# A change to a kernel

A Trainium2 kernel in raw Bass. Each change is traced through the code before it is run; then its result is given, and at the end why.

## The inputs

From the reference program:

~~~python
D_MODEL = 1024
BATCH = 1
SEQ = 256
DEPTH = 2
SSM_GROUP = 16
SSM_GROUPS = 32
SSM_WIDTH = SSM_GROUP * SSM_GROUPS
SSM_STATE = 64
N_HEADS = 8
HEAD_DIM = 64
V_DIM = 2 * HEAD_DIM
QK_WIDTH = N_HEADS * 2 * HEAD_DIM
ATTN_WIDTH = N_HEADS * V_DIM
Q_BLOCK = 128
ROPE_THETA = 10000.0
IN_COLS = SSM_WIDTH + 2 * QK_WIDTH + ATTN_WIDTH + 2 * D_MODEL
SPLITS = [SSM_WIDTH,
          SSM_WIDTH + QK_WIDTH,
          SSM_WIDTH + 2 * QK_WIDTH,
          SSM_WIDTH + 2 * QK_WIDTH + ATTN_WIDTH,
          SSM_WIDTH + 2 * QK_WIDTH + ATTN_WIDTH + D_MODEL]
D_FF = 2816
N_EXPERTS = 8
TOP_K = 2
N_DENSE = (DEPTH + 1) // 2
N_MOE = DEPTH // 2
EPS = 1e-6
SUBLN_EPS = 1e-5
kernel_name = 'hybrid_s5_diffattn_moe_trunk'
~~~

The reference program's inputs, by name, type and shape:

~~~text
x: float32 [1, 256, 1024]
positions: int32 [1, 256]
mix_norm: float32 [2, 1024]
w_in: float32 [2, 1024, 5632]
ssm_lambda_re: float32 [2, 32, 64]
ssm_lambda_im: float32 [2, 32, 64]
ssm_log_dt: float32 [2, 32]
ssm_b_re: float32 [2, 32, 64, 16]
ssm_b_im: float32 [2, 32, 64, 16]
ssm_c_re: float32 [2, 32, 16, 64]
ssm_c_im: float32 [2, 32, 16, 64]
ssm_d: float32 [2, 32, 16]
w_glu: float32 [2, 512, 512]
b_glu: float32 [2, 512]
lambda_q1: float32 [2, 64]
lambda_k1: float32 [2, 64]
lambda_q2: float32 [2, 64]
lambda_k2: float32 [2, 64]
subln: float32 [2, 128]
w_proj_ssm: float32 [2, 512, 1024]
w_proj_attn: float32 [2, 1024, 1024]
w_out: float32 [2, 1024, 1024]
ffn_norm: float32 [2, 1024]
dense_w_gate: float32 [1, 1024, 2816]
dense_w_up: float32 [1, 1024, 2816]
dense_w_down: float32 [1, 2816, 1024]
router_w: float32 [1, 1024, 8]
moe_w_gate: float32 [1, 8, 1024, 2816]
moe_w_up: float32 [1, 8, 1024, 2816]
moe_w_down: float32 [1, 8, 2816, 1024]
final_norm: float32 [1024]
~~~

## The kernel

This version passes the check below. Parts that the changes do not touch are left out, as marked.

~~~python
import math
from contextlib import ExitStack
import numpy as np
import concourse.bass as bass
from concourse import mybir
F32 = mybir.dt.float32
F32R = mybir.dt.float32r
BF16 = mybir.dt.bfloat16
I32 = mybir.dt.int32
U32 = mybir.dt.uint32
ALU = mybir.AluOpType
ACT = mybir.ActivationFunctionType
AX_X = mybir.AxisListType.X
P = 128
SEQ, D, DEPTH = 256, 1024, 2
NT = SEQ // P
KD = D // P
GROUPS, GCH, STATE = 32, 16, 64
PAIRS = GROUPS * STATE // P
SSM_W = GROUPS * GCH
CT = SSM_W // P
LAGS = 4
BLK = SEQ // LAGS
QUADS = PAIRS // 4
HEADS, HD = 8, 64
SCALE = HD ** -0.5
FF, EXPERTS = 2816, 8
FB = 256
NJ = FF // FB
EPS, SUB_EPS = 1e-6, 1e-5
DOUBLINGS = [1 << n for n in range(6)]
PROLOGUE = 0
NEG = -1.0e30
MAX_ROUNDS = EXPERTS + 3
TWO_PI_HI, TWO_PI_MID = 6.28125, 0.0019350051879882812
TWO_PI_LO = 2 * math.pi - TWO_PI_HI - TWO_PI_MID
ROUND = 12582912.0
PI_IN = 3.1415925
SLOT = 2048
SEG = 33
NRAW, NW, AHEAD = 4, 3, 2
RAW_POS = [i % 4 if i < 24 else (i - 24) % 3 for i in range(SEG)]
RAW_USES = [RAW_POS.count(p) for p in range(NRAW)]
GROUP_BLOCK = 512
BLOCK_COUNT = 18
U_BLOCK, GLU, GA1, PS0, PA0, WO0 = 0, 10, 11, 12, 14, 16
PAIR_OF = [0, 1, 0, 1, 0, 1, 0, 0, 0, 3, 0, 3, 0, 3, 1, 0, 3, 1]
LATE_SLOTS = [(GLU, 0, 1), (GA1, 0, 2), (GA1, 1, 2), (PA0, 0, 2), (PS0, 0, 1), (PS0 + 1, 0, 1), (PA0, 1, 2),
              (PA0 + 1, 0, 2), (PA0 + 1, 1, 2), (WO0, 0, 2), (WO0 + 1, 0, 2), (WO0, 1, 2), (WO0 + 1, 1, 2)]
EVAC_BY_ACT = {0, 5, 6, 7, 8, 9, 10, 11}
ACCA_L = 2 * len(EVAC_BY_ACT)
ACCV_L = 2 * (BLOCK_COUNT - len(EVAC_BY_ACT))
def slot_block(i):
    if i < 20:
        return i // 2, i % 2, 2
    return LATE_SLOTS[i - 20]
BU_AT = {7: 0, 9: 1, 11: 2, 13: 3}
STATES_AT = {s + 1: b for s, b in BU_AT.items()}
# ... lines 59 to 66 stand in the diff
def lam_init(l):
    return 0.8 - 0.6 * math.exp(-0.3 * l)
FFN_SLOTS = [("g", 0), ("u", 0)]
for _j in range(NJ - 1):
    FFN_SLOTS += [("g", _j + 1), ("u", _j + 1), ("d", _j)]
FFN_SLOTS += [("d", NJ - 1)]
FFN_AT = {what: i for i, what in enumerate(FFN_SLOTS)}
NB = 6
ROUND_SLOTS = [(w, 0, h) for w in "gu" for h in range(2)]
ROUND_SLOTS += [("g", 1, 0), ("g", 1, 1), ("u", 1, 0), ("u", 1, 1)]
for _j in range(2, NB - 1):
    ROUND_SLOTS += [("g", _j, 0), ("d", 2 * _j - 4, 0), ("g", _j, 1), ("d", 2 * _j - 3, 0), ("u", _j, 0), ("u", _j, 1)]
ROUND_SLOTS += [("g", NB - 1, 0), ("u", NB - 1, 0)] + [("d", _m, 0) for _m in range(2 * NB - 6, NJ)]
ROUND_AT = {what: i for i, what in enumerate(ROUND_SLOTS)}
LAST_UP = [ROUND_AT["u", j, 1 if j < NB - 1 else 0] for j in range(NB)]
SCATTERS = [(0, 0, 6), (0, 1, 7), (1, 0, 0), (1, 1, 1)]
NR, RAHEAD = 5, 3
LOADED = NR + RAHEAD
ROUND_POS = [i % 5 if i < 25 else (i - 25) % 4 for i in range(SEG)]
ROUND_USES = [ROUND_POS.count(p) for p in range(NR)]
COLUMN_ARRAYS = [
    ("b_glu", DEPTH * CT, lambda a: by_chunk(a["b_glu"][:, SSM_ORDER], CT)),
    ("ssm_d", DEPTH * PAIRS, lambda a: lag_rows(a["ssm_d"])),
    ("lam_re", DEPTH * PAIRS, lambda a: by_chunk(a["ssm_lambda_re"], PAIRS)),
    ("lam_im", DEPTH * PAIRS, lambda a: by_chunk(a["ssm_lambda_im"], PAIRS)),
    ("log_dt", DEPTH * PAIRS, lambda a: np.repeat(a["ssm_log_dt"].reshape(DEPTH, PAIRS, 2).transpose(2, 0, 1), STATE, 0)),
    ("subln", DEPTH, lambda a: a["subln"].transpose(1, 0)),
    ("positions", NT, lambda a: np.ascontiguousarray(a["positions"].reshape(NT, P).transpose(1, 0)).view(np.float32)),
    ("inv_freq", HD // 2, lambda a: np.repeat(inv_freq(), P, 0)),
]
COL_AT = {n: sum(k for _, k, _ in COLUMN_ARRAYS[:i]) for i, (n, _, _) in enumerate(COLUMN_ARRAYS)}
COLUMNS = sum(k for _, k, _ in COLUMN_ARRAYS)
def before_in(pos, i):
    for back in range(i - 1, i - 1 - SEG, -1):
        if pos[back % SEG] == pos[i]:
            return back
def mixer_mid(l, s):
    todo = list(SETUP_MID.get(s, [])) if l == 0 else []
# ... lines 105 to 113 left out
def mixer_tail(l, s):
    todo = list(SETUP_TAIL.get(s, [])) if l == 0 else []
# ... lines 116 to 127 left out
for _l in range(DEPTH):
    TR += [(_l, "h1", g) for g in range(4)]
    for _s in range(SEG):
        for _w, _h in mixer_mid(_l, _s) + mixer_tail(_l, _s):
            if _w in ("wT", "o", "oT", "bT", "tT"):
# ... lines 133 to 144 left out
def trunk(nc, t):
    ctx = ExitStack()
    with ctx:
        here = [(nc.sbuf_base + 63) // 64 * 64]
        def at(name, shape, dt, addr):
            return nc.alloc_sbuf_tensor_at(name, list(shape), dt, offset=addr)
# ... lines 151 to 208 left out
        lamP = sb("lambda_powers", [P, 2, LAGS + 1, DEPTH * PAIRS])
        lamC = lamP[:, :, 1:LAGS + 1, :]
        gP = sb("zoh_powers", [P, 2, LAGS, DEPTH * PAIRS])
        w4 = sb("block_turn", [P, 2, DEPTH * PAIRS])
        m4 = sb("block_mag", [P, DEPTH * PAIRS])
        delta = sb("delta16", [P, GCH])
        U4 = sb("uT_lags", [P, PAIRS, BLK])
        a_q, a_k, a_v = room(8192), room(8192), room(8192)
        a_u, a_yh, a_yl = room(4096), room(4096), room(4096)
        a_tab = room(32768)
        a_rr = room(16384)
        a_att = room(6144)
        qT = at("qT", [P, HEADS, SEQ], F32, a_q)
        kT = at("kT", [P, HEADS, SEQ], F32, a_k)
        v = at("v_tok", [P, NT, D], F32, a_v)
        outsq = [at("square_out0", [P, D], F32, a_q), at("square_out1", [P, D], F32, a_u),
                 at("square_out2", [P, D], F32, a_hT)]
        grow = at("gain_row", [P, D], F32, a_q + 4096)
        xn = at("x_normed", [P, NT, D], F32, a_v)
        uS = at("uT_by_lag", [P, LAGS, CT, BLK], F32, a_u)
        zT = at("zT_by_lag", [P, LAGS, CT, BLK], F32, a_u)
        ySh = at("yS_hi", [P, CT, SEQ], F32R, a_yh)
        ySl = at("yS_lo", [P, CT, SEQ], F32R, a_yl)
        tab = at("s5_turns", [P, 2, PAIRS, BLK], F32, a_tab)
        Bt = at("s5_b_lags", [P, 2, PAIRS, STATE], F32, a_tab + 8192)
        Ere = at("s5_c_re", [P, PAIRS, LAGS + 1, GCH], F32, a_tab + 16384)
        Ein = at("s5_c_nim", [P, PAIRS, LAGS + 1, GCH], F32, a_tab + 21504)
        Tm = at("s5_direct", [P, PAIRS, LAGS, GCH], F32, a_tab + 26624)
        Dd = at("s5_d_diag", [P, PAIRS, GCH], F32, a_tab + 30720)
        gs = at("gate_ssm", [P, NT, D], F32, a_tab)
        ga = at("gate_attn", [P, NT, D], F32, a_tab + 8192)
        yBh = at("yB_hi", [P, KD, SEQ], F32R, a_tab + 16384)
        yBl = at("yB_lo", [P, KD, SEQ], F32R, a_tab + 24576)
        RI = at("s5_r", [P, 2, 4 * BLK], F32, a_rr)
        AB = at("s5_products", [P, 2, 2, 4 * BLK], F32, a_rr + 4096)
        SS = at("s5_states", [P, 2, 2, 4 * BLK], F32, a_rr + 8192)
        dec = at("s5_decay", [P, PAIRS, BLK], F32, a_rr + 12288)
        pw1 = at("setup_tmp1", [P, PAIRS, LAGS, GCH], F32, a_rr)
        pw2 = at("setup_tmp2", [P, PAIRS, LAGS, GCH], F32, a_rr + 4096)
        TS = at("s5_direct_lags", [P, PAIRS, GCH], F32, a_rr + 8192)
        Bl = [at(f"s5_b_powers{l}", [P, 2, PAIRS, LAGS, GCH], F32, (a_q, a_k)[l]) for l in range(DEPTH)]
        ABp = at("first_turn_products", [P, 2, 2, BLK * 4], F32, a_yh)
        gel = at("gelu_tmp", [P, QUADS, 4 * BLK], F32, a_yl)
        gth = at("gelu_tanh", [P, QUADS, 4 * BLK], F32, a_yh)
        glt = at("glu_tanh", [P, CT, SEQ], F32, a_rr)
        ropeA = at("rope_a", [P, 512], F32, a_att)
        ropeB = at("rope_b", [P, 512], F32, a_att + 2048)
        ropeC = at("rope_c", [P, 512], F32, a_att + 4096)
        prob = at("prob", [P, 2, 384], F32, a_att)
        wT = at("attn_wT", [P, 384], F32, a_att + 3072)
        osq = sb("o_square_out", [P, 256])
        osb = at("o_tok", [P, 256], F32, a_att + 4608)
        Braw = at("s5_b_raw", [P, 2, PAIRS, GCH], F32, a_att + 2048)
        act_t = at("act_ff", [P, 2 * SEQ], F32, a_q)
        sg = at("silu_g", [P, 2 * SEQ], F32, a_q + 2048)
        aTh = at("actT_hi", [P, 2, 2, SEQ], F32R, a_u)
        aTl = at("actT_lo", [P, 2, 2, SEQ], F32R, a_yh)
        hsh = at("hsT_hi", [P, KD, P], F32R, a_k)
        hsl = at("hsT_lo", [P, KD, P], F32R, a_k + 4096)
        moe_act = at("eact_tok", [P, 512], F32, a_q)
        moe_sg = at("esilu_g", [P, 512], F32, a_q + 2048)
        bTh = at("eactT_hi", [P, 2, 4, P], F32R, a_hT)
        bTl = at("eactT_lo", [P, 2, 4, P], F32R, a_hT + 4096)
        rawx = at("w_raw_more", [P, 1, SLOT], F32, a_tab + 8192)
        whx = [at("w_hi_more0", [P, 1, SLOT], F32R, a_rr), at("w_hi_more1", [P, 1, SLOT], F32R, a_tab + 16384)]
        wlx = [at("w_lo_more0", [P, 1, SLOT], F32R, a_rr + 8192), at("w_lo_more1", [P, 1, SLOT], F32R, a_tab + 24576)]
        ysh = at("y_slots_hi", [P, D], F32R, a_yh)
        ysl = at("y_slots_lo", [P, D], F32R, a_yl)
        S = at("select", [P, NT, P], F32, a_att)
        ST = at("selectT", [P, SEQ], F32R, a_att + 1024)
        gfin = at("final_gain", [P, D], F32, a_u)
        outt = at("out_tok", [P, NT, D], F32, a_k)
        mp = [a_tab]
        def rt(name, shape, dt=F32):
            a = mp[0]
            mp[0] += size(shape, dt)
            return at(name, shape, dt, a)
        rw = rt("router_w", [P, KD, EXPERTS])
        rwh = rt("router_w_hi", [P, KD, EXPERTS], F32R)
        rwl = rt("router_w_lo", [P, KD, EXPERTS], F32R)
        lgT = rt("logits_by_expert", [P, SEQ])
# ... lines 290 to 304 left out
        Mb = rt("chosen_bf16", [P, NT, 8], BF16)
        belowf = rt("below_f", [P, P])
        ones = rt("ones", [P, P])
        cnt = rt("expert_counts", [P, 8])
        over = rt("over", [P, 8])
        overc = rt("over_cum", [P, 8])
        ohr = rt("over_round", [P, 3, 8])
        prod = rt("over_prod", [P, 3, 1 + 2 * NT, 8])
        picked = rt("over_picked", [P, 3, 1 + 2 * NT])
        placeR = rt("round_place", [P, NT, 12])
        gateR = rt("round_gate", [P, NT, 12])
        eF = rt("round_expert_f", [P, 12])
        eI = rt("round_expert", [P, 12], I32)
        rF = rt("rounds_f", [P, 1])
        rI = rt("rounds", [P, 1], I32)
        iota128 = rt("iota128", [P, P])
        iotai = rt("iota_int", [P, P], I32)
        pcol = rt("place_now", [P, NT])
        gcol = rt("gate_now", [P, NT])
        sp_ = [a_k]
        def su(name, shape, dt=F32):
            a = sp_[0]
            sp_[0] += size(shape, dt)
            return at(name, shape, dt, a)
        posi = cols[:, COL_AT["positions"]:COL_AT["positions"] + NT].bitcast(I32)
        posf = su("positions_f", [P, NT])
        ang = su("angle", [P, NT * 32 + DEPTH * PAIRS])
        angk = su("angle_turns", [P, NT * 32 + DEPTH * PAIRS])
        angr = su("angle_rest", [P, NT * 32 + DEPTH * PAIRS])
        rows_ = su("rows", [P, 4 * DEPTH * HD])
        lamv = rows_[:, 0:4 * DEPTH * HD].rearrange("p (n l d) -> p n l d", n=4, l=DEPTH)
        invf = cols[:, COL_AT["inv_freq"]:COL_AT["inv_freq"] + HD // 2]
        lamp = su("lambda_prod", [P, 2, DEPTH, HD])
        lams = su("lambda_sum", [P, 2, DEPTH])
        lame = su("lambda_exp", [P, 2, DEPTH])
        dtt = su("ssm_dt", [P, DEPTH, PAIRS])
        q1 = su("ssm_q1", [P, DEPTH, PAIRS])
        q2 = su("ssm_q2", [P, DEPTH, PAIRS])
        q3 = su("ssm_q3", [P, DEPTH, PAIRS])
        q4 = su("ssm_q4", [P, DEPTH, PAIRS])
        Craw = at("s5_c_raw", [P, 2, PAIRS, GCH], F32, a_att)
        assert here[0] <= nc.sbuf_usable_end, (here[0], nc.sbuf_usable_end)
        assert mp[0] <= a_tab + 8192 and sp_[0] <= a_k + 8192
        PS = ctx.enter_context(nc.psum_tensor("psum", [P, 8, 512], F32))
        def bank(b):
            return PS[:, b, :]
        s_raw = [sem(f"raw_landed{p}") for p in range(NR)]
        s_hi, s_lo, s_used = sem("w_hi_ready"), sem("w_lo_ready"), sem("w_used")
        s_x0, s_cols, s_c, s_b = sem("x_landed"), sem("columns_landed"), sem("c_landed"), sem("b_landed")
        s_lam = sem("lambda_rows_landed")
        s_gf, s_rw, s_out = sem("final_gain_landed"), sem("router_landed"), sem("out_stored")
        s_pool, s_dve, s_actc = sem("pool_step"), sem("dve_step"), sem("act_step")
        s_const = sem("constants_ready")
        s_q1, s_lams, s_lame = sem("decay_angle_ready"), sem("lambda_sums_ready"), sem("lambda_exp_ready")
        s_ang, s_trig, s_dt = sem("angles_ready"), sem("trig_ready"), sem("dt_ready")
        s_bl, s_e, s_tmz, s_tm = sem("b_powers_ready"), sem("c_powers_ready"), sem("direct_zeroed"), sem("direct_landed")
        s_u4, s_zt = sem("u_lags_landed"), sem("z_landed")
        s_ss, s_rstd, s_xn = sem("norm_sum"), sem("norm_rstd_ready"), sem("x_normed_ready")
        s_gr, s_xf, s_ft = sem("gain_row_landed"), sem("x_summed"), sem("dense_down_written")
        s_tr, s_thi = sem("tr_written"), sem("tr_hi_taken")
        s_trf = [sem("tr_free_even"), sem("tr_free_odd")]
        s_acc, s_accA, s_accV = sem("acc_written"), sem("acc_taken_act"), sem("acc_taken_dve")
        s_rope = sem("roped")
        s_bu, s_buf, s_rot = sem("bu_written"), sem("bu_taken"), sem("turned_back")
        s_yc, s_yv = sem("y_products"), sem("y_taken")
        s_gsq, s_gin, s_gth, s_yg, s_ygh, s_ygl = (sem("gelu_square"), sem("gelu_inner"), sem("gelu_tanh_ready"),
                                                   sem("gelu_ready"), sem("yS_hi_ready"), sem("yS_lo_ready"))
        s_sc, s_nb, s_ex, s_w = sem("scores_written"), sem("exp_bias_ready"), sem("exp_ready"), sem("attn_w_ready")
        s_osq, s_ors, s_on = sem("o_squared"), sem("o_rstd_ready"), sem("o_normed")
        s_m = sem("m_ready")
        s_alo = sem("actT_lo_ready")
        s_gu, s_sg, s_act = sem("gate_up_written"), sem("silu_ready"), sem("act_ready")
        s_lg, s_route = sem("exp_second_ready"), sem("routed")
        s_M = sem("choices_ready")
        s_rwh, s_rwl = sem("router_w_hi_ready"), sem("router_w_lo_ready")
        s_S, s_ysh, s_ysl, s_scat, s_scatv = sem("select_ready"), sem("y_hi_ready"), sem("y_lo_ready"), sem("scattered"), sem("scatter_taken")
        s_fin = sem("out_ready")
        s_one, s_grow = sem("one_row_ready"), sem("first_gain_spread")
        s_w4, s_turn = sem("block_turn_ready"), sem("turns_ready")
        R_TR = len(ROUND_TR)
        TR0 = len(TR)
# ... lines 386 to 416 left out
        def by_block(a):
            return a[:, :, :].rearrange("p c (k j) -> p (c k) j", j=LAGS)
# ... lines 419 to 462 left out
        def dve_split(dve, seg, i, r=None, ahead=False):
            dve.wait_ge(s_hi, nslot(seg, i + (SEG + 1 if ahead else 1), r))
            h, l_ = split_of(seg, i)
            nc.vector.tensor_tensor(l_, raw_of(seg, i), h.bitcast(F32), ALU.subtract).then_inc(s_lo, 1)
        def split_ahead(split, eng, seg, i):
            if i + AHEAD < SEG:
                split(eng, seg, i + AHEAD)
            elif seg < 2:
                split(eng, seg + 1, i + AHEAD - SEG)
# ... lines 472 to 479 left out
            def do(self, ins):
                ins.then_inc(self.s, 1)
                self.n += 1
            def settle(self):
                if self.r is None:
                    self.eng.wait_ge(self.s, self.n)
                else:
                    self.eng.wait_ge(self.s, self.r * self.per + self.n)
        block = ctx.enter_context(nc.Block())
        @block.sync
        def _(sp):
# ... lines 491 to 504 left out
            def load_s5(l):
                sp.dma_start(Braw[:, :, :, :], t["s5_b"][l]).then_inc(s_b, 16)
                sp.dma_start(Craw[:, :, :, :], t["s5_c"][l]).then_inc(s_c, 16)
            def rows(g, q):
                return slice(64 * g + GCH * q, 64 * g + GCH * (q + 1))
            def quad(a, g, d, q):
                return a[rows(g, d), :, :].rearrange("c (t q) k -> c t q k", q=4)[:, :, q, :]
            def u_to_lags(l):
                sp.wait_ge(s_accA, ACCA_L * l + 2)
                for q in range(4):
                    for d in range(LAGS):
                        for g in range(2):
                            sp.dma_start(quad(U4, g, d, q), uS[rows(g, q), LAGS - 1 - d, :, :]).then_inc(s_u4, 16)
            def z_from_lags(l):
                sp.wait_ge(s_yv, QUADS * (l + 1))
                for q in range(4):
                    for j in range(LAGS):
                        for g in range(2):
                            sp.dma_start(zT[rows(g, q), j, :, :], quad(U4, g, j, q)).then_inc(s_zt, 16)
            def shift_direct(l):
                sp.wait_ge(s_tmz, l + 1)
                sp.wait_ge(*freed(TR_AT[l, "tT", 0]))
                for d in range(LAGS):
                    for e in range(d + 1):
                        for g in range(2):
                            sp.dma_start(Tm[rows(g, d), :, LAGS - 1 - d + e, :], TS[rows(g, e), :, :]).then_inc(s_tm, 16)
# ... lines 531 to 572 left out
        def start_turns(own, l, V=nc.vector):
# ... lines 574 to 581 left out
        def double_turns(own, n, V=nc.vector, scratch=None):
# ... lines 583 to 593 left out
            own.do(V.tensor_tensor(T[:, 0], T[:, 0], u, ALU.subtract))
# ... lines 595 to 652 left out
        def _(act):
# ... lines 654 to 682 left out
            def setup_taken(l, w, h):
# ... lines 684 to 686 left out
                if w == "bT":
                    i = nc.scalar.activation(Bt[:, h // 2, 8 * (h % 2):8 * (h % 2) + 8, :].rearrange("p q n -> p (q n)"), b, ACT.Copy)
                else:
                    i = nc.scalar.activation(TS[:, :, :].rearrange("p q n -> p (q n)"), b[:, 0:PAIRS * GCH], ACT.Copy)
                i.then_inc(s_trf[n % 2], 1)
            act_split(act, 0, 0)
            for l in range(DEPTH):
# ... lines 694 to 701 left out
                for s in range(SEG):
                    if s == 2:
                        if l:
                            act.wait_ge(s_zt, 16 * 32)
                        for q in range(2):
                            act.wait_ge(s_acc, 2 * B0 + q + 1)
                            nc.scalar.activation(uS[:, :, 2 * q:2 * q + 2, :].rearrange("p i c k -> p i (c k)"),
                                                 bank(q).rearrange("p (n i) -> p i n", i=LAGS), ACT.Copy).then_inc(s_accA, 1)
# ... lines 710 to 750 left out
                    if s < SEG - 1:
                        split_ahead(act_split, act, seg, s)
                    if l == 0:
                        for w, h in SETUP_TAIL.get(s - 1, []) + SETUP_MID.get(s, []):
# ... lines 755 to 800 left out
                if l == 0:
                    split_ahead(act_split, act, seg, SEG - 1)
                    for j in range(NJ):
                        if j < NJ - 1:
                            split_ahead(act_split, act, 1, FFN_AT["g", j + 1] - AHEAD)
                            split_ahead(act_split, act, 1, FFN_AT["u", j + 1] - AHEAD)
# ... lines 807 to 812 left out
                        split_ahead(act_split, act, 1, FFN_AT["d", j] - AHEAD)
# ... lines 814 to 818 left out
                    split_ahead(act_split, act, 1, SEG - 2)
# ... lines 820 to 865 left out
        def _(dve):
# ... lines 867 to 910 left out
            def constants():
                dve.wait_ge(s_lame, 1)
                dve.wait_ge(s_trig, 3)
                own.do(V.tensor_tensor(nlam[:, :], lame[:, 1], lame[:, 0], ALU.subtract))
# ... lines 915 to 931 left out
                own.do(V.tensor_tensor(f(q4), f(lim), f(lim), ALU.mult))
                own.settle()
                own.do(V.tensor_scalar(f(q1), f(q1), -1.0, None, ALU.add))
                own.do(V.tensor_tensor(f(q3), f(q3), f(q4), ALU.add))
                own.settle()
                own.do(V.reciprocal(f(dtt), f(q3)))
                own.settle()
                own.do(V.tensor_tensor(f(s5fr), f(q1), f(lre), ALU.mult))
                own.do(V.tensor_tensor(f(q4), f(q2), f(lim), ALU.mult))
                own.do(V.tensor_tensor(f(s5fi), f(q2), f(lre), ALU.mult))
                own.do(V.tensor_tensor(f(q3), f(q1), f(lim), ALU.mult))
                own.settle()
                own.do(V.tensor_tensor(f(s5fr), f(s5fr), f(q4), ALU.add))
                own.do(V.tensor_tensor(f(s5fi), f(s5fi), f(q3), ALU.subtract))
                own.settle()
                own.do(V.tensor_tensor(f(s5fr), f(s5fr), f(dtt), ALU.mult))
                own.do(V.tensor_tensor(f(s5fi), f(s5fi), f(dtt), ALU.mult))
                def cmul(o, a, b, t1, t2, t3, t4):
                    own.settle()
                    own.do(V.tensor_tensor(t1, a[0], b[0], ALU.mult))
                    own.do(V.tensor_tensor(t2, a[1], b[1], ALU.mult))
                    own.do(V.tensor_tensor(t3, a[0], b[1], ALU.mult))
                    own.do(V.tensor_tensor(t4, a[1], b[0], ALU.mult))
                    own.settle()
                    own.do(V.tensor_tensor(o[0], t1, t2, ALU.subtract))
                    own.do(V.tensor_tensor(o[1], t3, t4, ALU.add))
                t1, t2, t3, t4 = (flat(a) for a in (q1, q2, q3, q4))
                lam = [(lr[:, d], li[:, d]) for d in range(LAGS + 1)]
                cmul(lam[2], lam[1], lam[1], t1, t2, t3, t4)
                cmul(lam[3], lam[2], lam[1], t1, t2, t3, t4)
                cmul(lam[4], lam[2], lam[2], t1, t2, t3, t4)
                w2 = (flat(dtt), angk[:, 0:DEPTH * PAIRS])
                c1 = (flat(s5c), flat(s5s))
                cmul(w2, c1, c1, t1, t2, t3, t4)
                cmul((w4[:, 0], w4[:, 1]), w2, w2, t1, t2, t3, t4)
                own.do(V.tensor_tensor(m4[:, :], flat(s5m), flat(s5m), ALU.mult))
                own.settle()
# ... lines 969 to 974 stand in the diff
                own.settle()
            def b_powers(l, part):
                if part == 0:
                    dve.wait_ge(s_b, 16 * (l + 1))
                ls = slice(l * PAIRS, (l + 1) * PAIRS)
                full = [P, PAIRS, LAGS, GCH]
                br, bi = (Braw[:, c].rearrange("p q (o n) -> p q o n", o=1).to_broadcast(full) for c in range(2))
                gr, gi = (gP[:, c, :, ls].rearrange("p d (q o) -> p q d o", o=1).to_broadcast(full) for c in range(2))
                x1, x2 = pw1[:, :, :, :], pw2[:, :, :, :]
                if part == 0:
                    own.do(V.tensor_tensor(x1, br, gr, ALU.mult))
                    own.do(V.tensor_tensor(x2, bi, gi, ALU.mult))
                    own.settle()
                    V.tensor_tensor(Bl[l][:, 0], x1, x2, ALU.subtract).then_inc(s_bl, 1)
                    dve.wait_ge(s_bl, 2 * l + 1)
                    return
                own.do(V.tensor_tensor(x1, br, gi, ALU.mult))
                own.do(V.tensor_tensor(x2, bi, gr, ALU.mult))
                own.settle()
                V.tensor_tensor(Bl[l][:, 1], x1, x2, ALU.add).then_inc(s_bl, 1)
                dve.wait_ge(s_bl, 2 * l + 2)
            def c_powers(l, part):
                ls = slice(l * PAIRS, (l + 1) * PAIRS)
                if part == 0:
                    dve.wait_ge(s_c, 16 * (l + 1))
                    if l == 0:
                        own.do(V.tensor_reduce(delta[:, :], ident[:, :].rearrange("p (r c) -> p c r", c=GCH), AX_X, ALU.add))
                    own.do(V.tensor_copy(Ere[:, :, 0, :], Craw[:, 0]))
                    own.do(V.tensor_scalar(Ein[:, :, 0, :], Craw[:, 1], -1.0, None, ALU.mult))
                    own.settle()
                    own.do(V.tensor_tensor(Dd[:, :, :], dlag[:, l, :].rearrange("p (q o) -> p q o", o=1).to_broadcast([P, PAIRS, GCH]),
                                           delta[:, :].rearrange("p (o n) -> p o n", o=1).to_broadcast([P, PAIRS, GCH]), ALU.mult))
                x1, x2 = pw1[:, :, :, :], pw2[:, :, :, :]
                cr, ci = (Craw[:, c].rearrange("p q (o n) -> p q o n", o=1).to_broadcast([P, PAIRS, LAGS, GCH]) for c in range(2))
                pr, pi = (lamC[:, c, :, ls].rearrange("p d (q o) -> p q d o", o=1).to_broadcast([P, PAIRS, LAGS, GCH])
                          for c in range(2))
                if part == 0:
                    own.do(V.tensor_tensor(x1, cr, pr, ALU.mult))
                    own.do(V.tensor_tensor(x2, ci, pi, ALU.mult))
                    own.settle()
                    own.do(V.tensor_tensor(Ere[:, :, 1:LAGS + 1, :], x1, x2, ALU.subtract))
                    own.settle()
                    return
# ... lines 1018 to 1026 stand in the diff
                i = V.scalar_tensor_tensor(dst, src, scale, hi.bitcast(F32), ALU.mult, ALU.subtract)
                if last:
                    i.then_inc(s_trf[n % 2], 1)
            def norm_lo(l, which, g):
                n = TR_AT[l, ("h1", "h2")[which], g]
                q, kh = g // 2, g % 2
                dve.wait_ge(s_thi, thi[0] + ((0, 2, 1, 3).index(g) if (l, which) == (0, 0) else g) + 1)
                at_ = (slice(None), slice(4 * kh, 4 * kh + 4), slice(q * P, (q + 1) * P))
                V.tensor_tensor(hTl[at_], bank(norm_bank(l, which, g)).rearrange("p (k n) -> p k n", n=P), hTh[at_].bitcast(F32),
                                ALU.subtract).then_inc(s_trf[n % 2], 1)
            def norm_tail(l, which):
                norm_lo(l, which, 0)
                norm(2 * l + which, 1, [0])
                norm_lo(l, which, 1)
                norm(2 * l + which, 1, [1])
                for g in (2, 3):
                    norm_lo(l, which, g)
                thi[0] += 4
            def rope(l, b, q):
                blk = BLOCK_COUNT * l + b
                dve.wait_ge(s_acc, 2 * blk + q + 1)
                if b > 1 and q == 0:
                    dve.wait_ge(s_tr, TR_AT[l, "qkT", 2 * (b - 1) + 1] + 1)
                src = bank(2 * PAIR_OF[b] + q).rearrange("p (g h f) -> p g h f", g=8, h=2)
                A = ropeA if q == 0 else ropeC
                Av = A[:, :].rearrange("p (g h f) -> p g h f", g=8, h=2)
                Bv = ropeB[:, :].rearrange("p (g h f) -> p g h f", g=8, h=2)
                cs, sn, ns = cosT[:, q, :], sinT[:, q, :], nsinT[:, q, :]
                bc3 = lambda a: a.rearrange("p (g f) -> p g f", g=1).to_broadcast([P, 8, 32])
                own.do(V.tensor_tensor(Av[:, :, 0, :], src[:, :, 0, :], bc3(cs), ALU.mult))
                own.do(V.tensor_tensor(Av[:, :, 1, :], src[:, :, 1, :], bc3(cs), ALU.mult))
                own.do(V.tensor_tensor(Bv[:, :, 0, :], src[:, :, 1, :], bc3(ns), ALU.mult))
                V.tensor_tensor(Bv[:, :, 1, :], src[:, :, 0, :], bc3(sn), ALU.mult).then_inc(s_accV, 1)
                accv[0] += 1
                dve.wait_ge(s_accV, accv[0])
                own.settle()
                V.tensor_tensor(A[:, :], A[:, :], ropeB[:, :], ALU.add).then_inc(s_rope, 1)
                rp[0] += 1
                dve.wait_ge(s_rope, rp[0])
            accv, rp = [0], [0]
            def states(l, b):
# ... lines 1068 to 1079 left out
                own.do(V.tensor_tensor(RI[:, 1], A[:, 1], B[:, 0], ALU.subtract))
# ... lines 1081 to 1092 left out
                own.do(V.tensor_tensor(SS[:, b % 2, 0], A[:, 0], B[:, 1], ALU.subtract))
# ... lines 1094 to 1114 left out
            dve_split(dve, 0, 0)
            for l in range(DEPTH):
# ... lines 1117 to 1121 left out
                dve_split(dve, seg, 1)
# ... lines 1123 to 1125 left out
                for s in range(SEG):
# ... lines 1127 to 1148 left out
                        i.then_inc(s_w, 1)
                    if kt is not None:
                        dve.wait_ge(s_gsq, QUADS * l + kt + 1)
                        V.scalar_tensor_tensor(gel[:, kt, :], gel[:, kt, :], 1 / 0.044715, yb, ALU.add, ALU.mult).then_inc(s_gin, 1)
                    if 0 <= s - 18 < HEADS:
                        h = s - 18
                        n = TR_AT[l, "oT", h]
                        thi[0] += 1
                        dve.wait_ge(s_thi, thi[0])
                        if h == 0:
                            dve.wait_ge(s_yc, QUADS * (l + 1))
                        lo_of(yBl[:, h, :], bank(4 + n % 2)[:, 0:256], yBh[:, h, :], subg[:, l:l + 1], n)
                    if 0 <= s - 16 < HEADS:
                        h = s - 16
                        n = TR_AT[l, "wT", h]
                        dve.wait_ge(s_tr, n + 1)
                        if h:
                            dve.wait_ge(s_tr, TR_AT[l, "o", h - 1] + 1)
                        V.tensor_copy(wT[:, :], bank(4 + n % 2)[:, 0:384]).then_inc(s_trf[n % 2], 1)
                    if kt is not None:
                        dve.wait_ge(s_gth, QUADS * l + kt + 1)
                        V.scalar_tensor_tensor(U4[:, 4 * kt:4 * kt + 4, :].rearrange("p q k -> p (q k)"), gth[:, kt, :], 1.0, yb,
                                               ALU.add, ALU.mult).then_inc(s_yv, 1)
                    if 0 <= s - 15 < HEADS:
                        h = s - 15
                        dve.wait_ge(s_sc, HEADS * l + h + 1)
                        own.do(V.tensor_reduce(mx[:, 0:2], PS[:, 2:4, 256:384], AX_X, ALU.max))
                        own.do(V.tensor_reduce(mx[:, 2:4], PS[:, 2:4, 0:256], AX_X, ALU.max))
                        own.settle()
                        V.tensor_scalar(nb[:, :], mx[:, :], -SCALE, None, ALU.mult).then_inc(s_nb, 1)
                    if 0 <= s - 17 < HEADS:
                        h = s - 17
                        dve.wait_ge(s_ors, HEADS * l + h + 1)
                        for q in range(NT):
                            i = V.tensor_scalar(osb[:, q * P:(q + 1) * P], osb[:, q * P:(q + 1) * P], ors[:, q:q + 1],
                                                None, ALU.mult)
                        i.then_inc(s_on, 1)
                    if s == Z_LANDED_AT:
# ... lines 1187 to 1202 stand in the diff
                        rope(l, (s - 2) // 2, 0)
                    if s in (5, 7, 9, 11):
                        rope(l, (s - 3) // 2, 1)
                    if s == 23:
                        dve.wait_ge(s_ygh, 2 * (l + 1))
                        V.scalar_tensor_tensor(by_block(ySl), by_lag(zT), 0.25, by_block(ySh).bitcast(F32), ALU.mult,
                                               ALU.subtract).then_inc(s_ygl, 1)
                    if s in (28, 30):
                        for g in (s - 28, s - 27):
                            n = TR_AT[l, "mT", g]
                            thi[0] += 1
                            dve.wait_ge(s_thi, thi[0])
                            lo_of(hTl[:, 2 * g:2 * g + 2, :].rearrange("p k n -> p (k n)"), bank(4 + n % 2),
                                  hTh[:, 2 * g:2 * g + 2, :].rearrange("p k n -> p (k n)"), 0.5, n)
                    if s in (25, 26, 27, 29):
                        out_block(l, {25: PS0, 26: PS0 + 1, 27: PA0, 29: PA0 + 1}[s])
                    if s in (27, 29):
                        cs = slice(0, 512) if s == 27 else slice(512, 1024)
                        dve.wait_ge(s_accV, accv[0])
                        for q in range(NT):
                            i = V.tensor_tensor(gs[:, q, cs], gs[:, q, cs], ga[:, q, cs], ALU.add)
# ... lines 1224 to 1229 stand in the diff
                for b, q in ((WO0, 0), (WO0 + 1, 0), (WO0, 1)):
                    out_block(l, b, [q])
                norm(2 * l + 1, 0)
                out_block(l, WO0 + 1, [1])
                norm_tail(l, 1)
                if l == 0:
                    split_ahead(dve_split, dve, seg, SEG - 1)
                    for j in range(NJ):
                        if j < NJ - 1:
                            split_ahead(dve_split, dve, 1, FFN_AT["g", j + 1] - AHEAD)
                            split_ahead(dve_split, dve, 1, FFN_AT["u", j + 1] - AHEAD)
                        dve.wait_ge(s_sg, j + 1)
                        dve.wait_ge(s_gu, j + 1)
                        if j:
                            dve.wait_ge(s_alo, j)
                        V.tensor_tensor(act_t[:, :], sg[:, :], bank(gate_bank(j) + 1), ALU.mult).then_inc(s_act, 1)
                        split_ahead(dve_split, dve, 1, FFN_AT["d", j] - AHEAD)
                        if j in (1, 2):
                            b_powers(1, j - 1)
                        if j in (3, 4):
                            c_powers(1, j - 3)
                        if j == 4:
                            start_turns(own, 1)
                            own.settle()
                        if 4 <= j < 10:
                            turns(DOUBLINGS[j - 4:j - 3])
                        thi[0] += 1
                        dve.wait_ge(s_thi, thi[0])
                        V.tensor_tensor(aTl[:, j % 2].rearrange("p k n -> p (k n)"), act_t[:, :],
                                        aTh[:, j % 2].rearrange("p k n -> p (k n)").bitcast(F32),
                                        ALU.subtract).then_inc(s_alo, 1)
                    split_ahead(dve_split, dve, 1, SEG - 2)
                    def dense_sum(q, c):
                        dve.wait_ge(s_ft, 2 * q + c + 1)
                        i = V.tensor_tensor(x[:, q, c * 512:(c + 1) * 512], x[:, q, c * 512:(c + 1) * 512],
                                            bank(2 * q + c), ALU.add)
                        if c:
# ... lines 1267 to 1273 left out
            V.tensor_tensor(rwl[:, :, :], rw[:, :, :], rwh[:, :, :].bitcast(F32), ALU.subtract).then_inc(s_rwl, 1)
            dve_split(dve, 3, 0, PROLOGUE)
# ... lines 1276 to 1297 left out
            V.tensor_tensor(ex2[:, :], top[:, :, 1], top[:, :, 0], ALU.subtract).then_inc(s_lg, 1)
# ... lines 1299 to 1361 left out
            def hs_lo(n, g):
                V.tensor_tensor(hsl[:, 4 * g:4 * g + 4, :].rearrange("p k n -> p (k n)"), bank(4 + n % 2),
                                hsh[:, 4 * g:4 * g + 4, :].rearrange("p k n -> p (k n)").bitcast(F32),
                                ALU.subtract).then_inc(s_trf[n % 2], 1)
# ... lines 1366 to 1370 left out
            for i in range(1, RAHEAD):
                dve_split(dve, 3, i, PROLOGUE)
# ... lines 1373 to 1387 left out
            with dve.Fori(0, rounds) as r:
# ... lines 1389 to 1395 left out
                def act_lo(j):
                    t, n = hi_taken(f"act{j}"), block_width(j)
                    V.tensor_tensor(bTl[:, j % 2, 0:n // P].rearrange("p k n -> p (k n)"), bank(4 + t % 2)[:, 0:n],
                                    bTh[:, j % 2, 0:n // P].rearrange("p k n -> p (k n)").bitcast(F32),
                                    ALU.subtract).then_inc(s_trf[t % 2], 1)
                for i in range(SEG):
# ... lines 1402 to 1407 left out
                    round_split(dve_split, dve, i, r)
# ... lines 1409 to 1430 left out
                for c in range(2):
                    dve.wait_ge(s_ysh, r * 2 + (c + 1))
                    V.tensor_tensor(ysl[:, c * 512:(c + 1) * 512], bank(c), ysh[:, c * 512:(c + 1) * 512].bitcast(F32),
                                    ALU.subtract).then_inc(s_ysl, 1)
# ... lines 1435 to 1443 left out
        def _(pe):
# ... lines 1445 to 1472 left out
            def setup(l, w, h):
                b = tr_bank(TR_AT[l, w, h])
                pe.wait_ge(s_bl, 2 * l + (h // 2 + 1 if w == "bT" else 2))
                if w == "tT":
                    pe.wait_ge(s_e, l + 1)
                halves = [slice(64 * g, 64 * g + 64) for g in range(2)]
                if w == "bT":
                    for k in range(8):
                        for r in halves:
                            i = mm(b[r, k * STATE:(k + 1) * STATE],
                                   Bl[l][r, h // 2, 8 * (h % 2) + k, :, :].rearrange("p d n -> p (d n)"), ident[r, r],
                                   start=(k == 0), stop=(k == 7))
                else:
                    for p in range(PAIRS):
                        for c, E in enumerate((Ere, Ein)):
                            for r in halves:
                                mm(b[r, p * GCH:(p + 1) * GCH], Bl[l][r, c, p, :, :].rearrange("p d n -> p (d n)"), E[r, p, 0, :],
                                   start=(p == 0 and c == 0), stop=False)
                    for r in halves:
                        i = mm(b[r, 0:PAIRS * GCH], ident[r, r], Dd[r, :, :].rearrange("p q n -> p (q n)"), start=False, stop=True)
                i.then_inc(s_tr, 1)
            def between(l, todo):
                for what, h in todo:
# ... lines 1496 to 1535 left out
                    elif what in ("bT", "tT"):
                        setup(l, what, h)
                    elif what == "bu":
                        if h == 0:
                            pe.wait_ge(s_u4, 16 * 32 * (l + 1))
                            pe.wait_ge(*freed(TR_AT[l, "bT", 2]))
                            pe.wait_ge(*freed(TR_AT[l, "bT", 3]))
# ... lines 1543 to 1552 left out
                    elif what == "y":
# ... lines 1554 to 1559 left out
                        for k in range(4):
                            p = 4 * h + k
                            S = SS[:, h % 2, :, k * BLK:(k + 1) * BLK]
                            for g in range(2):
# ... lines 1564 to 1566 left out
                                mm(o[:, 1:BLK], Ere[r, p, 1:LAGS + 1, :].rearrange("p d n -> p (d n)"), S[r, 0, 0:BLK - 1], start=False, stop=False)
                                i = mm(o[:, 1:BLK], Ein[r, p, 1:LAGS + 1, :].rearrange("p d n -> p (d n)"), S[r, 1, 0:BLK - 1], start=False, stop=(k == 3))
# ... lines 1569 to 1810 left out
SSM_ORDER = np.arange(SSM_W).reshape(CT, 4, 2, GCH).transpose(0, 2, 1, 3).reshape(-1)
def lag_rows(d):
    rows = np.zeros((2, LAGS, GCH, DEPTH, PAIRS), d.dtype)
    rows[:, 0] = d.reshape(DEPTH, PAIRS, 2, GCH).transpose(2, 3, 0, 1)
# ... lines 1815 to 1849 left out
INPUTS = {
# ... lines 1851 to 1854 left out
    "s5_b": lambda a: np.stack([a[n].reshape(DEPTH, PAIRS, 2, STATE, GCH).transpose(0, 2, 3, 1, 4)
                                .reshape(DEPTH, P, PAIRS, GCH) for n in ("ssm_b_re", "ssm_b_im")], 2),
    "s5_c": lambda a: np.stack([a[n].reshape(DEPTH, PAIRS, 2, GCH, STATE).transpose(0, 2, 4, 1, 3)
                                .reshape(DEPTH, P, PAIRS, GCH) for n in ("ssm_c_re", "ssm_c_im")], 2),
# ... lines 1859 to 1877 left out
~~~

## The check

Each version is built for the chip and then run in the instruction-level simulator with its race detector on. The run must end, and the outputs must be finite and agree with the reference within bounds. A version can fail by a data race, a semaphore race, a deadlock, NaN or inf, wrong values, a read of memory that it has not written, or a refusal by the build. The simulator fills memory that was never written with NaN and refuses most reads of bytes that still belong to an earlier tile.

## Change 1, to the kernel above

~~~diff
--- before.py
+++ after.py
@@ -59,8 +59,8 @@
 Y_AT = {s + 2: b for s, b in BU_AT.items()}
 GELU_AT = {s + 3: b for s, b in BU_AT.items()}
 Z_LANDED_AT = 19
-SETUP_MID = {5: [("bT", 2), ("bT", 3)]}
-SETUP_TAIL = {4: [("bT", 0), ("bT", 1)], 5: [("tT", 0)]}
+SETUP_MID = {6: [("bT", 2), ("bT", 3)]}
+SETUP_TAIL = {5: [("bT", 0), ("bT", 1)], 7: [("tT", 0)]}
 FFN_SETUP = {4: ([("bT", 0), ("bT", 1)], [("bT", 2), ("bT", 3)]), 6: ([("tT", 0)], [])}
 def block_column(b):
     return (b - PS0 if b < PA0 else b - PA0 if b < WO0 else b - WO0) * 512
@@ -969,6 +969,7 @@
                 V.tensor_tensor(m4[:, :], m4[:, :], m4[:, :], ALU.mult).then_inc(s_w4, 1)
                 fr, fi = (flat(a).rearrange("p (o n) -> p o n", o=1).to_broadcast([P, LAGS, DEPTH * PAIRS])
                           for a in (s5fr, s5fi))
+                split_ahead(dve_split, dve, 0, 1)
                 tmp = [a[:, 8 * d:8 * d + 8].rearrange("p q d n -> p (q d n)")[:, 0:LAGS * DEPTH * PAIRS]
                        .rearrange("p (d n) -> p d n", d=LAGS) for d in range(2) for a in (pw1, pw2)]
                 cmul((gP[:, 0], gP[:, 1]), (lr[:, 0:LAGS], li[:, 0:LAGS]), (fr, fi), *tmp)
@@ -1018,9 +1019,9 @@
                 own.do(V.tensor_tensor(x1, cr, pi, ALU.mult))
                 own.do(V.tensor_tensor(x2, ci, pr, ALU.mult))
                 own.settle()
-                own.do(V.tensor_tensor(x1, x1, x2, ALU.add))
-                own.settle()
-                V.tensor_scalar(Ein[:, :, 1:LAGS + 1, :], x1, -1.0, None, ALU.mult).then_inc(s_e, 1)
+                x1, x2 = (a.rearrange("p q d n -> p q (d n)") for a in (x1, x2))
+                V.scalar_tensor_tensor(Ein[:, :, 1:LAGS + 1, :].rearrange("p q d n -> p q (d n)"), x1, -1.0, x2,
+                                       ALU.mult, ALU.subtract).then_inc(s_e, 1)
                 dve.wait_ge(s_e, l + 1)
             thi = [0]
             def lo_of(dst, src, hi, scale, n, last=True):
@@ -1187,16 +1188,12 @@
                         dve.wait_ge(s_ygh, 2 * l + 1)
                         V.scalar_tensor_tensor(by_block(ySl), by_lag(zT), 0.5, by_block(ySh).bitcast(F32),
                                                ALU.mult, ALU.subtract).then_inc(s_ygl, 1)
-                    if l == 0 and s < 5:
+                    if l == 0 and s in (0, 2, 3, 4):
                         split_ahead(dve_split, dve, seg, s)
                     if l == 0 and s == 0:
                         constants()
-                    if l == 0 and s == 1:
-                        b_powers(0, 0)
-                    if l == 0 and s == 2:
-                        b_powers(0, 1)
                     if l == 0 and s in (2, 3):
-                        c_powers(0, s - 2)
+                        b_powers(0, s - 2)
                     if s in STATES_AT:
                         states(l, STATES_AT[s])
                     if s in (4, 6, 8, 10):
@@ -1224,6 +1221,9 @@
                         i.then_inc(s_m, 1)
                     if s < SEG - 1 and (l or s >= 5):
                         split_ahead(dve_split, dve, seg, s)
+                    if l == 0 and s == 5:
+                        c_powers(0, 0)
+                        c_powers(0, 1)
                     if s == 21:
                         dve.wait_ge(s_accA, ACCA_L * l + 2 * sum(1 for k in range(GLU + 1) if k in EVAC_BY_ACT))
                         V.scalar_tensor_tensor(by_lag(zT), by_block(glt), 1.0, by_lag(zT), ALU.add, ALU.mult).then_inc(s_yg, 1)
~~~

### Trace

1. The hunks, in the order of the diff.
 - Tables: `bT` 2 and 3 go from mid 5 to mid 6, `bT` 0 and 1 from tail 4 to tail 5, `tT` 0 from tail 5 to tail 7. Touched: transpose banks, `s_tr`, `s_trf`, `Bl[0]`, `Bt`, `TS`.
 - `constants()`: `split_ahead(dve_split, dve, 0, 1)` is put in after the `m4` square. Touched: `s_hi`, `s_lo`, slot 3.
 - `c_powers` part 1: add, settle and negate become one `scalar_tensor_tensor` into `Ein`.
 - Slot loop on VectorE: the split of s=1 is skipped. `b_powers(0, 0)` and `(0, 1)` go from s=1, 2 to s=2, 3. The `c_powers` calls of s=2, 3 are removed.
 - End of the slot body: `c_powers(0, 0)` and `c_powers(0, 1)` both run at s=5. Touched: `Craw`, `pw1`, `pw2`, `Ere`, `Ein`, `Dd`, `s_c`, `s_e`.

2. Splits. `split_ahead` with i=1 calls `dve_split(dve, 0, 3)`. The condition `s in (0, 2, 3, 4)` gives slots 2, 4, 5 and 6. At s=0 the line before `constants()` does slot 2, then slot 3 follows inside `constants()`, then slot 4 at s=2. The `s_lo` increments therefore still come in slot order, each slot once. Slot 5 onward is covered by `s >= 5` giving slot 7. Count closed.

3. Could the split inside `constants()` block? It waits on `s_hi` for slot 3, which ScalarE produces at its own s=1. The split of slot 3 needs PE to be done with slot 0, and slots 0, 1 and 2 have already been split by VectorE at that point (`dve_split(dve, 0, 0)`, `dve_split(dve, seg, 1)`, then s=0). The trig results that VectorE needs were waited for at the head of `constants()`. The printed ScalarE lines before its s=1 split show no wait on the ZOH powers. No cycle is visible in the printed lines. The split increments `s_lo` and not the own semaphore, so it does not disturb the own count.

4. The new `Ein` expression. `x1 * -1.0 - x2` equals `-(x1 + x2)`, the old result. `x1` is [128, 16, 4, 16], dense, and merges to [128, 16, 64]. `Ein[:, :, 1:5, :]` has a row of 80 elements per pair, of which 64 are contiguous, so `(d n)` merges with step 1. `own.settle()` stands before it, so `x1` and `x2` have landed. Operands are all fp32 in SBUF, with all 128 partitions. It increments `s_e` once, as before. Closed.

5. `b_powers` at s=2, 3. It reads `Braw` at `a_att + 2048`, 2 * 16 * 16 * 4 = 2048 bytes. `ropeB` lies on the same bytes, 512 * 4 = 2048. Rope first runs at s=4 with `rope(0, 1, 0)`. Within s=3, part 1 ends with `dve.wait_ge(s_bl, 2)`, before that rope. The wait on `s_b` also stands before it. Read and load are both ordered before the overwrite. `gP` comes from s=0. Closed.

6. `c_powers` at s=5 reads `Craw`, whose address is `a_att`: [P, 2, 16, 16] fp32 is 2048 bytes per partition, so `a_att` to `a_att + 2048`. What else owns those bytes by s=5? `ropeA = at("rope_a", [P, 512], F32, a_att)` is exactly the same 2048 bytes.
 Who writes `ropeA`, and when? `if s in (4, 6, 8, 10): rope(l, (s - 2) // 2, 0)`; at l=0, s=4 this is `rope(0, 1, 0)`. With q=0, `A = ropeA`, and the two products into `Av[:, :, 0, :]` and `Av[:, :, 1, :]` fill all 512 columns, then the final add writes them again.
 So on VectorE the order is now: s=4 writes `ropeA` over `Craw`; s=5 runs `rope(0, 1, 1)` into `ropeC`; then the end of s=5 reads `Craw`. Before the change, `c_powers` read at s=2 and 3, ahead of the first rope.

7. Which fault does the overlap meet first? The load is `sp.dma_start(Craw..., t["s5_c"][l]).then_inc(s_c, 16)`. The only printed wait on `s_c` is `dve.wait_ge(s_c, 16 * (l + 1))` in `c_powers` part 0. It used to stand at s=2, before the rope write, and so ordered the DMA's write before the `ropeA` write. It now stands after it, at s=5.
 What does `rope(0, 1, 0)` wait for? `s_acc` for block 1; the `s_tr` wait needs b > 1, so it is skipped. Could `s_b` stand in for `s_c`? `Braw` is started before `Craw` on the same queue, so its completion says nothing about the later DMA. Could a later weight DMA stand in, through `s_raw`, PE and `s_acc`? The Trainium skill's DMA page says that completion is not FIFO per issuing engine, and that ordering comes from the DMA's own completion semaphore reaching its full count. Thus, on the printed lines, the `Craw` DMA write and the `ropeA` write are two writes to the same 2048 bytes with no wait on `s_c` between them. Some left-out sync or ScalarE line might wait on `s_c`; none printed does.

8. Were the race absent, what would follow? Either the DMA landed first, and `c_powers` copies rotated queries into `Ere` and `Ein` as the C matrices, or it landed later and damaged block 1's rope. `Ere` and `Ein` feed `tT` and every `y` product, so the values would be finite and wrong. The simulator may instead refuse the read as another tensor's bytes. All of these come after the s=4 write.

9. The other moved reads. `pw1` and `pw2` occupy `a_rr` to `a_rr + 8192`; `states(0, 0)` comes at s=8, after s=5, and `c_powers` ends by waiting on `s_e`. `TS` at `a_rr + 8192` (1024 bytes) shares bytes with `SS`. ScalarE now copies it at s=8 (`SETUP_TAIL.get(s - 1)`), the slot of `states(0, 0)`; the waits at the head of `states` are left out, so this cannot be settled.

10. `Bl[0]` spans all 8192 bytes at `a_q`, as does `qT`. `tT` now reads `Bl[0]` at tail 7, while `rope(0, 2, 0)` at s=6 waits for earlier `qkT` transposes. The lines that place `qkT` and evacuate it are left out, so whether `qT` is written before tail 7 is open. PE's wait for `s_e` at tail 7 is met by VectorE's s=5; no cycle shows.

11. Weighing. The overwrite of `Craw` by `ropeA` is certain from program order on VectorE, so a pass is very unlikely. The likely first fault in time is at s=4: the `ropeA` write no longer has the `s_c` wait in front of it, so it may be unordered with the `Craw` load. With the race detector on, a data race is expected to be reported there; wrong values are the fallback if an unseen wait orders the load.

Verdict before the run: it fails with a data race (chance of passing: 3 in 100).

### Result

The version read memory that it had not written, or went out of bounds.

~~~text
RuntimeError: Attempt to read data for sbuf tensor s5_c_raw_202 (id: 159) accessed memory that's potentially conflicting with
  - rope_a_123 (line 150, 
~~~

## Trying a fix

Step 6 found this fault. The message's "s5_c_raw" is `Craw` and its "rope_a" is `ropeA`, both at `a_att`; the read is `c_powers` at s=5. The message is cut after "line 150". Both the read and its `s_c` wait must come before `rope(0, 1, 0)`.

~~~diff
--- before.py
+++ after.py
@@ -1222,5 +1222,5 @@
                     if s < SEG - 1 and (l or s >= 5):
                         split_ahead(dve_split, dve, seg, s)
-                    if l == 0 and s == 5:
+                    if l == 0 and s == 3:
                         c_powers(0, 0)
                         c_powers(0, 1)
~~~

At the end of s=3 both parts of `c_powers` follow `b_powers(0, 1)`, whose `s_bl` wait frees `pw1` and `pw2`. The `s_c` wait and the `Craw` reads precede the s=4 write of `ropeA`. Counts and space stay as they are. The remaining risk is the later `tT`: its `Bl[0]` read against `qT`, and `TS` against `SS` at s=8. Both rest on left-out lines, so a hidden second fault is possible but less likely than a pass. Chance of passing: 68 in 100.

The patched version read memory that it had not written, or went out of bounds.

~~~text
RuntimeError: Attempt to read data for sbuf tensor s5_b_powers0_117 (id: 74) accessed memory that's potentially conflicting with
  - qT_88 (line 150, 
~~~

### A second try, on top of the first

The first try's fault is gone: the message no longer names `Craw`. A second fault that it hid now shows, the one step 10 left open. The message's "s5_b_powers0" is `Bl[0]` and its "qT" shares address `a_q`; the message is cut after "line 150". `setup` reads `Bl[0]` for every `bT` and for `tT`. `rope(0, 2, 0)` at s=6 waits for block 1's `qkT` transposes, so their copy into `qT` likely falls in s=6. Change 1 moved `bT` 2 and 3 to mid 6 and `tT` to tail 7. The message does not say which reader failed; `tT` is the likely one. A repair must put all readers ahead of `qT`. The earlier table does so, while a new address for `Bl[0]` would leave `TS` against `SS` open.

~~~diff
--- before.py
+++ after.py
@@ -60,6 +60,6 @@
 GELU_AT = {s + 3: b for s, b in BU_AT.items()}
 Z_LANDED_AT = 19
-SETUP_MID = {6: [("bT", 2), ("bT", 3)]}
-SETUP_TAIL = {5: [("bT", 0), ("bT", 1)], 7: [("tT", 0)]}
+SETUP_MID = {5: [("bT", 2), ("bT", 3)]}
+SETUP_TAIL = {4: [("bT", 0), ("bT", 1)], 5: [("tT", 0)]}
 FFN_SETUP = {4: ([("bT", 0), ("bT", 1)], [("bT", 2), ("bT", 3)]), 6: ([("tT", 0)], [])}
 def block_column(b):
~~~

The `Bl[0]` reads and the `TS` copy return to slots that passed before the change, so `qT` and `SS` come after them again. `b_powers` ends at s=3 and `c_powers` directly after it, ahead of the first `bT` at tail 4. The hoisted split, the later `b_powers` and the single `Ein` instruction stay. Sizes and counts do not change. A small risk remains in the split inside `constants()`, but both runs got past it. Chance of passing: 94 in 100.

The patched version passed the check.

The patched version passed in the simulator and was not run on a chip. The patch cures both overlaps by order. It gives up the table move of `bT` and `tT` and the delay of `c_powers` to s=5, but keeps the split inside `constants()`, `b_powers` at s=2 and 3 and the single `Ein` instruction.

"must come before" and "must put all readers ahead" are too strong: other offsets for `Craw` and `Bl[0]`, where free space allows, would also part the bytes. That `tT` is the reader, and when `qT` is filled, are guesses at left-out lines; no run shows that all four `bT` had to move back.

## Why change 1 failed

The deciding rule is the stated check: most reads of bytes that still belong to another tile are refused. Before the change, `c_powers` waited on `s_c` and read at s=2 and s=3, and VectorE program order put the first rope after it.

The second fault falls under the same rule. There the slot tables of `setup` set the distance between the last read of `Bl[0]` and the first fill of `qT`. With the earlier tables that read came in time, and the last run passed with them. Which line of the tables was at fault stays open.

A chip would be harmed by the first fault: with the load landed first, `Ere` and `Ein` would be built from rotated values (not run).

The trace in hindsight. Steps 6 and 8 reached the overlap, and step 8 even offered that the simulator "may instead refuse the read". The error is step 11: "a data race is expected to be reported there". It ranked a `Craw` load taken as unordered first, although step 7 admitted that left-out lines might order that load.

The late read needed no such line: VectorE program order puts it after the rope on every schedule. With the load landed before the rope's write, the check therefore pointed to a refused read. What ordered the load, the message does not say.

Step 11 also named wrong values as the fallback if the load is ordered, and step 8 led with them, though the checker refuses the read before any value is compared.

Step 10 left `Bl[0]` against `qT` open, and the run of the first try showed that this conflict was real. The `TS` and `SS` sharing of step 9 was never reported. The patched version puts the copy back in its old slot, so its pass says nothing of `tT` at tail 7 on that point.

To carry over. When reads of a raw or intermediate tensor are moved later in a kernel with hand-placed addresses, list every tensor that shares bytes with it and the slot of its first write. If that write precedes the moved read, by one engine's program order or through waits between engines, forecast the refused stale read ahead of a race that depends on unseen waits. Do this for every read that the change moves, since the first refusal hides the next.
